# A change to a kernel

A Trainium2 kernel in raw Bass. Each change is traced through the code before it is run; then its result is given, and at the end why.

## The inputs

From the reference program:

~~~python
D_MODEL = 1024
BATCH = 1
SEQ = 512
DEPTH = 1
CHUNK = 64
HEAD_DIM = 64
HA_Q = 8
HA_KV = 2
HA_GROUP = HA_Q // HA_KV
WINDOW = 128
WIN_CHUNKS = WINDOW // CHUNK
HB = 8
B_PAST_CHUNKS = 8
B_BAND = (B_PAST_CHUNKS + 1) * CHUNK
REL_CLIP = 256
T5_BUCKETS = 32
T5_MAX_DIST = 128
N_GROUPS = 4
EXPERTS_PER_GROUP = 8
EXPERT_FF = 256
TOP_K = 2
EPS = 1e-6
NEG = -1e30
N_BRANCH = 2
A_Q = HA_Q * HEAD_DIM
A_KV = HA_KV * HEAD_DIM
B_W = HB * HEAD_DIM
IN_COLS = A_Q + 2 * A_KV + 3 * B_W
SPLITS = (A_Q, A_Q + A_KV, A_Q + 2 * A_KV, A_Q + 2 * A_KV + B_W, A_Q + 2 * A_KV + 2 * B_W)
kernel_name = "hybrid_chunk_causal_swa_sink_relpos_hier_moe"
_drawn_inputs = setup_inputs
def setup_inputs(seed: int = 0) -> dict:
    key = jax.random.key(seed)
    ks = jax.random.split(key, 24)
    f32 = jnp.float32
    nrm = lambda k, shape, scale: jax.random.normal(k, shape, f32) * scale
    L, D = DEPTH, D_MODEL
    return {
        "x": nrm(ks[0], (BATCH, SEQ, D), 1.0),
        "t5_table": nrm(ks[1], (T5_BUCKETS, HA_Q), 0.5),
        "mix_norm_g": 1.0 + nrm(ks[2], (L, D), 0.05),
        "w_in": nrm(ks[3], (L, D, IN_COLS), D ** -0.5),
        "attn_sinks": nrm(ks[4], (L, HA_Q), 0.5),
        "relpos_table": nrm(ks[5], (L, 2 * REL_CLIP + 1, HB), 0.5),
        "w_branch_a": nrm(ks[6], (L, A_Q, D), A_Q ** -0.5),
        "w_branch_b": nrm(ks[7], (L, B_W, D), B_W ** -0.5),
        "w_gate": nrm(ks[8], (L, D, N_BRANCH * D), D ** -0.5),
        "b_gate": nrm(ks[9], (L, N_BRANCH * D), 0.1),
        "w_out": nrm(ks[10], (L, D, D), D ** -0.5),
        "ffn_norm_g": 1.0 + nrm(ks[11], (L, D), 0.05),
        "w_router_group": nrm(ks[12], (L, D, N_GROUPS), D ** -0.5),
        "b_router_group": nrm(ks[13], (L, N_GROUPS), 0.01),
        "w_router_expert": nrm(ks[14], (L, D, N_GROUPS * EXPERTS_PER_GROUP), D ** -0.5),
        "b_router_expert": nrm(ks[15], (L, N_GROUPS * EXPERTS_PER_GROUP), 0.01),
        "w_expert_gate": nrm(ks[16], (L, N_GROUPS, EXPERTS_PER_GROUP, D, EXPERT_FF), D ** -0.5),
        "w_expert_up": nrm(ks[17], (L, N_GROUPS, EXPERTS_PER_GROUP, D, EXPERT_FF), D ** -0.5),
        "w_expert_down": nrm(ks[18], (L, N_GROUPS, EXPERTS_PER_GROUP, EXPERT_FF, D), EXPERT_FF ** -0.5),
        "final_norm_g": 1.0 + nrm(ks[19], (D,), 0.05),
    }
def setup_inputs(seed=0):
    import zlib
    import numpy as np
    out = dict(_drawn_inputs(seed))
    spreads = {}
    factors = {'attn_sinks': 8.0, 'b_gate': 2.931, 'b_router_group': 10.859, 'b_router_expert': 3.198}
    for name, (base, spread) in spreads.items():
        noise = np.random.default_rng([zlib.crc32(name.encode()), seed]).standard_normal(out[name].shape)
        drawn = base * np.exp(spread * noise) if base else spread * noise
        out[name] = __import__('jax').numpy.asarray(drawn.astype(out[name].dtype))
    for name, factor in factors.items():
        out[name] = (out[name] * factor).astype(out[name].dtype)
    return out
~~~

## The kernel

This version passes the check below. Parts that the changes do not touch are left out, as marked.

~~~python
import numpy as np
import concourse.bass as bass
from concourse import mybir
from contextlib import ExitStack
P = 128
D = 1024
S = 512
NT = S // P
KT = D // P
HD = 64
NG, EPG, FF = 4, 8, 256
NE = NG * EPG
NR = NG + NE
EPS = 1e-6
CH = 64
OVF = 16
NCH = NE + OVF
RELMAX = 256
MASK = -8e30
PRE = 50
P_F, P_V, P_GATE, P_BR, P_OUT = 2, 14, 18, 34, 42
EP = 6
SPLIT = 4
RAW = 24
UN = RAW // EP
STEPS = 4
FIRST = RAW - 4
MOE = EP * NE
C_ID, C_II, C_TRI, C_ONE, C_IDX, C_PRI, C_T32, C_PCOL, C_TOK, C_THR, C_ROW, C_W = 0, 128, 192, 320, 448, 480, 512, 592, 593, 600, 608, 672
def build(nc, x_in, pre_w, moe_w, gains, w_router, b_router, b_gate, t5_table, relpos, sinks, cst_in, onehot_in, out):
    f32, f32r, i32 = mybir.dt.float32, mybir.dt.float32r, mybir.dt.int32
    ACT, ALU, AX = mybir.ActivationFunctionType, mybir.AluOpType, mybir.AxisListType.X
    diag_d = nc.dram_tensor("diag_d", [8, 1024], f32).ap()
    h2_d = nc.dram_tensor("h2_d", [S, D], f32).ap()
    y_d = nc.dram_tensor("y_d", [NCH * CH, D], f32).ap()
    with ExitStack() as ctx:
        base = (nc.sbuf_base + 63) // 64 * 64
        ctx.enter_context(nc.sbuf_tensor("arena", [P, (nc.sbuf_usable_end - base) // 4 - 16], f32))
        KB = 1024
        def at(name, shape, dt, kb):
            return nc.alloc_sbuf_tensor_at(name, shape, dt, offset=base + int(kb * KB))
        def sem(name):
            return ctx.enter_context(nc.semaphore(name))
# ... lines 44 to 53 left out
        Z = 103.375
# ... lines 55 to 58 left out
        gate_ab = [at("gate_a", [P, 2, NT, 512], f32, 0), at("gate_b", [P, 2, NT, 512], f32, Z + 16)]
        oT_hi = at("oT_hi", [P, 8, S], f32r, Z + 36)
        oT_lo = at("oT_lo", [P, 8, S], f32r, Z + 52)
        h_tmp = at("h_tmp", [P, 2, D], f32, Z + 36)
# ... lines 63 to 76 left out
        h2 = at("h2", [P, NT, D], f32, Z + 0)
# ... lines 78 to 91 left out
        PRE_SLOT = [(17 + FIRST + (s - PRE) % 4) % RAW for s in range(4)]
        bank = [ctx.enter_context(nc.psum_tensor(f"bank{i}", [P, 512], f32)) for i in range(6)]
        wide = ctx.enter_context(nc.psum_tensor("wide", [P, 1024], f32))
# ... lines 95 to 97 left out
        ss, ms, rstd = small[:, 0:12], small[:, 12:24], small[:, 24:36]
        mhalf = small[:, 36:40]
# ... lines 100 to 106 left out
        cst_in_s, gain_in, tab_in, diag_st, toep_in, bg_in, wr_in, x_back = [
            sem(n) for n in ("cst_in", "gain_in", "tab_in", "diag_st", "toep_in", "bg_in", "wr_in", "x_back")]
        raw_in = [sem(f"raw_in{j}") for j in range(RAW)]
        hi_done, lo_done, lo_pool = sem("hi_done"), sem("lo_done"), sem("lo_pool")
        sumsq, rstd_ok, h_ok, pool_ch, dve_ch = [sem(n) for n in ("sumsq", "rstd_ok", "h_ok", "pool_ch", "dve_ch")]
        tr_ps, tr_hi, tr_lo = sem("tr_ps"), sem("tr_hi"), sem("tr_lo")
        revA_ps, revA_ok, revB_ok = sem("revA_ps"), sem("revA_ok"), sem("revB_ok")
        pe_steps, qkv_ev = sem("pe_steps"), sem("qkv_ev")
# ... lines 115 to 117 left out
        gate_add, gate_ok, mul_ok, merge_ok, x_add = [sem(n) for n in ("gate_add", "gate_ok", "mul_ok", "merge_ok", "x_add")]
# ... lines 119 to 131 left out
        def ge(eng, s, v):
            if not isinstance(v, int) or v > 0:
                eng.wait_ge(s, v)
        def wait_apart(eng, seen, s, v):
            eng.wait_ge(s, v)
            eng.sem_inc(seen, 1)
        def tiles(cols):
            return cols.rearrange("p (i q) -> p i q", i=NT)
        def raw_count(j, rounds):
            pre = len([p for p in range(PRE) if PRE_SLOT[p % 4] == j])
            return 16 * (pre + (j >= FIRST)) + 16 * rounds
        UNITS = [(pr, g, i) for pr in range(8) for g in range(2) for i in range(NT)]
        NU = len(UNITS)
# ... lines 145 to 160 left out
        def _(sp):
            def piece(p, s):
                j = PRE_SLOT[s]
                if not isinstance(p, int) or p >= SPLIT:
                    wait_apart(sp, sp_seen, lo_done, p - 3)
                src = pre_w[p] if isinstance(p, int) else pre_w[bass.ds(p, 1)].rearrange("a p n -> p (a n)")
                sp.dma_start(raw[j][:, :], src).then_inc(raw_in[j], 16)
# ... lines 168 to 176 left out
            sp.dma_start(rel_sb[:, :], relpos).then_inc(tab_in, 16)
            sp.dma_start(nsink[:, 0:8], sinks.partition_broadcast(P)).then_inc(tab_in, 16)
            sp.dma_start(rbias, b_router.partition_broadcast(P)).then_inc(tab_in, 16)
            for p in range(2, 4):
                piece(p, p)
            sp.wait_ge(revA_ok, 1)
            sp.wait_ge(revB_ok, 2)
            sp.dma_start(diag_d, diag[:, :]).then_inc(diag_st, 16)
            sp.wait_ge(diag_st, 16)
            sp.dma_start(biasA[:, :, :], bass.AP(tensor=diag_d.tensor, offset=640,
                                                ap=[[1, P], [1024, 8], [1, 256]])).then_inc(toep_in, 16)
            sp.dma_start(biasB[:, :, :], bass.AP(tensor=diag_d.tensor, offset=0,
                                                ap=[[1, P], [1024, 8], [1, 512]])).then_inc(toep_in, 16)
            piece(4, 0)
            piece(5, 1)
            def bias_in(k):
                sp.dma_start(bg_ab[k][:, :, :].rearrange("p a n -> p (a n)"),
                             b_gate[1024 * k:1024 * k + 1024].partition_broadcast(P)).then_inc(bg_in, 16)
            sp.wait_ge(h_ok, NT)
            bias_in(0)
            with sp.Fori(0, 7) as t:
# ... lines 198 to 208 left out
            def expert_piece(j, e, k):
                src = moe_w[e, k] if isinstance(e, int) else moe_w[bass.ds(e, 1), k].rearrange("a p n -> p (a n)")
                sp.dma_start(raw[j][:, :], src).then_inc(raw_in[j], 16)
            def round_piece(m, u, k):
                if isinstance(m, int) and m == NE - 1:
                    expert_piece(EP * u + k, m, 4 + k)
                else:
                    expert_piece(EP * u + k, m + 1 if k < 4 else m, k)
            def store_y(c, b):
                sp.wait_ge(y_act, c + 1)
                wait_apart(sp, sp_seen, y_dve, c + 1)
                dst = y_d[bass.ds(c * CH, CH)]
                sp.dma_start(dst, y_sb[:, b, :]).then_inc(y_st[b], 16)
# ... lines 222 to 241 left out
            def load_and_store(m, u, last=False):
                for k in range(2 if last else EP):
                    if k < 5:
                        wait_apart(sp, sp_seen, lo_done, m * 5 + (PRE + 4 + k + 1))
                    else:
                        wait_apart(sp, sp_seen, lo_pool, m + 1)
                    round_piece(m + UN, u, k)
                store_y(m, u % 2)
# ... lines 250 to 273 left out
        def _(pool):
            n_ch = [0]
            def link(ins):
                n_ch[0] += 1
                ins.then_inc(pool_ch, 1)
                pool.wait_ge(pool_ch, n_ch[0])
            link(pool.memset(mhalf, -0.5))
            link(pool.memset(zeros[:, :], 0.0))
            pool.dma_start(y_d[NE * CH:NCH * CH].rearrange("(a p) n -> p a n", p=P),
                           zeros[:, :].unsqueeze(1).broadcast_to([P, OVF * CH // P, D])).then_inc(zero_st, 16)
            def rstd_of(n):
                pool.wait_ge(sumsq, 4 * n + 4)
                c = slice(4 * n, 4 * n + 4)
                link(pool.tensor_scalar(ms[:, c], ss[:, c], 1.0 / D, EPS, ALU.mult, ALU.add))
                pool.tensor_tensor(rstd[:, c], ms[:, c], mhalf, ALU.pow).then_inc(rstd_ok, 1)
                pool.wait_ge(rstd_ok, n + 1)
            rstd_of(0)
            pool.wait_ge(toep_in, 32)
            link(pool.memset(biasB[64:128, :, 448:512], MASK))
            link(pool.memset(biasA[64:128, :, 0:64], MASK))
# ... lines 294 to 301 left out
            def gather(c, r):
                pool.tensor_copy(gidx[:, r:r + 1], map_sb[:, bass.ds(c, 1)]).then_inc(gidx_ok, 1)
                wait_apart(pool, pool_seen, gidx_ok, c + 1)
                pool.indirect_dma_start(out=xg[:, r, :], out_offset=None, in_=h2_d,
                                        in_offset=bass.IndirectOffsetOnAxis(ap=gidx[:, r:r + 1], axis=0),
                                        bounds_check=S - 1, oob_is_err=False).then_inc(xg_in[r], 16)
            def last_piece_lo(hi_count, j, s):
                pool.wait_ge(hi_done, hi_count)
                pool.tensor_tensor(w_lo[:, s, :], raw[j][:, :], w_hi[:, s, :].bitcast(f32), ALU.subtract).then_inc(lo_pool, 1)
            for c in range(4):
                gather(c, c)
            def rounds(t, last=False):
                for u in range(UN):
                    m, k = t * UN + u, 1 if last and u == UN - 1 else 5
                    last_piece_lo(m * EP + (PRE + 4 + k + 1), EP * u + k, (PRE + 4 + EP * u + k) % SPLIT)
                    if not last:
                        pool.wait_ge(xt_ps, m + 1)
                        gather(m + 4, u)
# ... lines 320 to 341 left out
        def _(act):
            def hi(n, s, j):
                act.activation(w_hi[:, s, :], raw[j][:, :], ACT.Copy).then_inc(hi_done, 1)
            def pre_hi(p, s, first=False):
                j = PRE_SLOT[s]
                if first:
                    act.wait_ge(raw_in[j], 16)
                else:
                    if isinstance(p, int) and p < 6:
                        act.wait_ge(pe_steps, 8)
                    else:
                        act.wait_ge(pe_steps, p * 4 - 12)
                    act.wait_ge(raw_in[j], p * 4 + (16 - 4 * s) if s < 4 else 0)
                hi(p, s, j)
            def squares(n, i):
                ge(act, sumsq, 4 * n + i)
                act.activation(wide[:, :], x[:, i, :], ACT.Square, accum_out=ss[:, 4 * n + i:4 * n + i + 1]).then_inc(sumsq, 1)
            def tr_evac(n, i, half):
                m = 8 * n + 2 * i + half
                act.wait_ge(tr_ps, m + 1)
                act.activation(hT_hi[:, 4 * half:4 * half + 4, i * P:(i + 1) * P],
                               bank[4 + m % 2][:, :].rearrange("p (k q) -> p k q", k=4), ACT.Copy).then_inc(tr_hi, 1)
            for i in range(NT):
                act.wait_ge(x_in_s[i], 16)
                squares(0, i)
            for p in range(2):
                pre_hi(p, p, first=True)
            act.wait_ge(revA_ps, 1)
            act.activation(diag[:, 640:1024], bank[3][0:8, 0:384], ACT.Copy, scale=8.0).then_inc(revA_ok, 1)
            for p in range(2, 4):
                pre_hi(p, p, first=True)
            for i in range(NT):
                for half in range(2):
                    tr_evac(0, i, half)
            for q in range(2):
                if q == 0:
                    act.wait_ge(pe_steps, 4)
                act.activation(kaT[:, 256 * q:256 * q + 256], bank[0][:, 256 * q:256 * q + 256], ACT.Copy).then_inc(qkv_ev, 1)
            pre_hi(4, 0)
            pre_hi(5, 1)
            for q in range(2):
                act.activation(va[:, 2 * q:2 * q + 2, :], bank[1][:, 256 * q:256 * q + 256].rearrange("p (a n) -> p a n", a=2),
                               ACT.Copy).then_inc(qkv_ev, 1)
            def qk_block(b, flip):
                for f in range(3):
                    pre_hi(b * 4 + (6 + f), (6 + f) % 4)
                for f in range(4):
                    act.wait_ge(pe_steps, b * 16 + (STEPS * (P_F + 3) + f + 1))
                    if flip:
                        dst = tiles(qkT[:, bass.ds(b * 4 + f, 1), :].rearrange("p a n -> p (a n)"))
                        act.activation(dst, tiles(bank[f][:, :])[:, :, ::-1], ACT.Copy).then_inc(qkv_ev, 1)
                    else:
                        act.activation(qkT[:, 4 * b + f, :], bank[f][:, :], ACT.Copy).then_inc(qkv_ev, 1)
                pre_hi(b * 4 + 9, 9 % 4)
# ... lines 396 to 427 left out
            with act.Fori(0, 2) as n:
                for s in range(4):
# ... lines 430 to 432 left out
                    for k in range(2):
                        for i in range(NT):
                            g = gate_ab[k][:, bass.ds(n, 1), i, :].rearrange("p a n -> p (a n)")
                            act.wait_ge(gate_add, n * 4 + (8 * k + i + 1))
                            act.activation(g, g, ACT.Sigmoid).then_inc(gate_ok, 1)
            with act.Fori(0, 2) as n:
                for s in range(4):
                    pre_hi(n * 4 + (38 + s), (38 + s) % 4)
            for i in range(NT):
                for half in range(2):
                    tr_evac(1, i, half)
            for s in range(4):
                pre_hi(46 + s, (46 + s) % 4)
            act.wait_ge(wr_in, 16)
            act.wait_ge(merge_ok, 8)
            act.activation(wrs[:, :, 0:64], wr[:, :, :], ACT.Copy).then_inc(wr_hi_ok, 1)
            for i in range(NT):
                act.wait_ge(x_add, 5 + i)
                squares(1, i)
            for i in range(NT):
                act.wait_ge(h_ok, NT + i + 1)
                act.dma_start(h2_d[i * P:(i + 1) * P], h2[:, i, :]).then_inc(h2_st, 16)
                for half in range(2):
                    tr_evac(2, i, half)
            act.wait_ge(h2_st, 16 * NT)
            act.wait_ge(lgT_ps, 1)
            act.activation(rt2[:, 0:512], bank[7], ACT.Copy).then_inc(lgT_ok, 1)
            for k in range(4):
                act.wait_ge(pe_steps, STEPS * (PRE + k - 3))
                act.wait_ge(raw_in[FIRST + k], raw_count(FIRST + k, 0))
                hi(None, (PRE + k) % SPLIT, FIRST + k)
            act.wait_ge(ex_in, 1)
# ... lines 465 to 469 left out
            def xt_evac(c, b):
                act.wait_ge(xt_ps, c + 1)
                act.activation(xT[:, b, :, 0:CH], bank[4][:, :].rearrange("p (k q) -> p k q", k=KT), ACT.Copy).then_inc(xt_hi, 1)
            def gu_evac(b, used):
                act.wait_ge(moe_used, used)
                act.activation(gu_sb[:, b, :], bank[b][:, :], ACT.Copy).then_inc(gu_ok, 1)
            def sigmoid(c):
                act.wait_ge(h_ps, c + 1)
                act.activation(sg[:, :], bank[2][:, 0:P], ACT.Sigmoid).then_inc(sig_ok, 1)
            def hid_split(c, b):
                act.wait_ge(hid_ok, c + 1)
                hv = hidT[:, b, :, :].rearrange("p f (a c) -> p f a c", a=3)
                src = hid[:, :].rearrange("p (f c) -> p f c", f=2)
                act.activation(hv[:, :, 0, :], src, ACT.Copy)
                act.activation(hv[:, :, 2, :], src, ACT.Copy).then_inc(hid_hi, 1)
            def y_evac(b, used, stored):
                act.wait_ge(moe_used, used)
                ge(act, y_st[b], stored)
                act.activation(y_sb[:, b, 0:512], bank[5][0:CH, :], ACT.Copy).then_inc(y_act, 1)
            def round_hi(m, u, t, k):
                j = EP * u + k
                act.wait_ge(moe_used, m * EP + (k + 1))
                act.wait_ge(raw_in[j], t * 16 + raw_count(j, 1))
                hi(None, (PRE + 4 + j) % SPLIT, j)
# ... lines 494 to 542 left out
        def _(dve):
            n_ch = [0]
            def link(ins):
                n_ch[0] += 1
                ins.then_inc(dve_ch, 1)
                dve.wait_ge(dve_ch, n_ch[0])
            def lo(hi_count, s, j):
                dve.wait_ge(hi_done, hi_count)
                dve.tensor_tensor(w_lo[:, s, :], raw[j][:, :], w_hi[:, s, :].bitcast(f32), ALU.subtract).then_inc(lo_done, 1)
            def pre_lo(p, s):
                lo(p + 1, s, PRE_SLOT[s])
            def tr_lo_of(n, i, half):
                m = 8 * n + 2 * i + half
                dst = slice(4 * half, 4 * half + 4), slice(i * P, (i + 1) * P)
                dve.wait_ge(tr_hi, m + 1)
                dve.tensor_tensor(hT_lo[:, dst[0], dst[1]], bank[4 + m % 2][:, :].rearrange("p (k q) -> p k q", k=4),
                                  hT_hi[:, dst[0], dst[1]].bitcast(f32), ALU.subtract).then_inc(tr_lo, 1)
            def norm(n, i, dst):
                dve.scalar_tensor_tensor(out=dst, in0=x[:, i, :], scalar=rstd[:, 4 * n + i:4 * n + i + 1], in1=gain[:, :],
                                         op0=ALU.mult, op1=ALU.mult).then_inc(h_ok if n < 2 else out_ok, 1)
            dve.wait_ge(tab_in, 80)
            dve.tensor_scalar(diag[:, 255:640], rel_sb[:, 0:385], 8.0, None, ALU.mult).then_inc(revB_ok, 1)
            dve.tensor_scalar(diag[:, 0:255], rel_sb[:, 0:1].broadcast_to([8, 255]), 8.0, None, ALU.mult).then_inc(revB_ok, 1)
            dve.tensor_scalar(nsink[:, 8:16], nsink[:, 0:8], -1.0, None, ALU.mult).then_inc(sink_ok, 1)
            for p in range(2):
                pre_lo(p, p)
            dve.wait_ge(rstd_ok, 1)
            dve.wait_ge(gain_in, 16)
            norm(0, 0, h_tmp[:, 0, :])
            norm(0, 1, h_tmp[:, 1, :])
            for i in range(NT):
                for half in range(2):
                    tr_lo_of(0, i, half)
                if i + 2 < NT:
                    norm(0, i + 2, h_tmp[:, i % 2, :])
            for p in range(2, 6):
                pre_lo(p, p % 4)
            with dve.Fori(0, 4) as b:
                for s in range(4):
                    pre_lo(b * 4 + (6 + s), (6 + s) % 4)
            def gate_bias(k, n, i):
                blk = n if isinstance(n, int) else bass.ds(n, 1)
                sq = (lambda v: v) if isinstance(n, int) else (lambda v: v.rearrange("p a n -> p (a n)"))
                dve.wait_ge(pe_steps, n * 16 + (STEPS * (P_GATE + 8 * k + 3) + i + 1))
                dve.tensor_tensor(sq(gate_ab[k][:, blk, i, :]), bank[i][:, :], sq(bg_ab[k][:, blk, :]), ALU.add).then_inc(gate_add, 1)
# ... lines 588 to 625 left out
                    gate_bias(1, n, i)
                pre_lo(n * 4 + 33, 33 % 4)
            dve.wait_ge(gate_ok, 16)
            with dve.Fori(0, 2) as c:
                for s in range(3):
                    pre_lo(c * 4 + (38 + s), (38 + s) % 4)
                for k in range(2):
                    for i in range(NT):
                        g = gate_ab[k][:, bass.ds(c, 1), i, :].rearrange("p a n -> p (a n)")
                        dve.wait_ge(pe_steps, c * 16 + (STEPS * (P_BR + 1 + 2 * k) + i + 1))
                        dve.tensor_tensor(g, g, bank[4 * k + i][:, :], ALU.mult).then_inc(mul_ok, 1)
                for i in range(NT):
                    g0, g1 = [gate_ab[k][:, bass.ds(c, 1), i, :].rearrange("p a n -> p (a n)") for k in range(2)]
                    dve.wait_ge(mul_ok, c * 8 + (5 + i))
                    dve.tensor_tensor(g0, g0, g1, ALU.add).then_inc(merge_ok, 1)
                pre_lo(c * 4 + 41, 41 % 4)
            for i in range(NT):
                for half in range(2):
                    tr_lo_of(1, i, half)
            for c in range(2):
                if c == 0:
                    for s in range(3):
                        pre_lo(46 + s, (46 + s) % 4)
                    dve.wait_ge(x_back, 16)
                for i in range(NT):
                    dve.wait_ge(pe_steps, STEPS * (P_OUT + 3 + 4 * c) + i + 1)
                    xv = x[:, i, 512 * c:512 * c + 512]
                    dve.tensor_tensor(xv, xv, bank[i][:, :], ALU.add).then_inc(x_add, 1)
                if c == 0:
                    pre_lo(49, 49 % 4)
            dve.wait_ge(wr_hi_ok, 1)
            dve.tensor_tensor(wrs[:, :, 64:128], wr[:, :, :], wrs[:, :, 0:64].bitcast(f32), ALU.subtract).then_inc(wr_lo_ok, 1)
            dve.wait_ge(rstd_ok, 2)
            dve.wait_ge(gain_in, 32)
            for i in range(NT):
                norm(1, i, h2[:, i, :])
                if i >= 1:
                    for half in range(2):
                        tr_lo_of(2, i - 1, half)
            for half in range(2):
                tr_lo_of(2, NT - 1, half)
            def col(a, *dims):
                n = int(np.prod(dims))
                v = rt[:, a:a + n]
                if len(dims) == 2:
                    v = v.rearrange("p (a b) -> p a b", a=dims[0])
                if len(dims) == 3:
                    v = v.rearrange("p (a b c) -> p a b c", a=dims[0], b=dims[1])
                return v
            def over(v, shape):
                return v.unsqueeze(2).broadcast_to(shape)
            L = rt[:, 0:144].rearrange("p (i n) -> p i n", i=NT)
# ... lines 678 to 783 left out
            def round_lo(m, u, k):
                j = EP * u + k
                lo(m * EP + (PRE + 4 + k + 1), (PRE + 4 + j) % SPLIT, j)
            def xt_lo_of(c, b):
                dve.wait_ge(xt_hi, c + 1)
                dve.tensor_tensor(xT[:, b, :, CH:P], bank[4][:, :].rearrange("p (k q) -> p k q", k=KT),
                                  xT[:, b, :, 0:CH].bitcast(f32), ALU.subtract).then_inc(xt_lo, 1)
            def swiglu(c):
                dve.wait_ge(sig_ok, c + 1)
                dve.tensor_tensor(sil[:, :], bank[2][:, 0:P], sg[:, :], ALU.mult).then_inc(sil_ok, 1)
                dve.wait_ge(sil_ok, c + 1)
                dve.tensor_tensor(hid[:, :], bank[2][:, P:2 * P], sil[:, :], ALU.mult).then_inc(hid_ok, 1)
            def hid_lo_of(c, b):
                dve.wait_ge(hid_hi, c + 1)
                hv = hidT[:, b, :, :].rearrange("p f (a c) -> p f a c", a=3)
                dve.tensor_tensor(hv[:, :, 1, :], hid[:, :].rearrange("p (f c) -> p f c", f=2),
                                  hv[:, :, 0, :].bitcast(f32), ALU.subtract).then_inc(hid_lo, 1)
            def y_evac(b, used, stored):
                dve.wait_ge(moe_used, used)
                ge(dve, y_st[b], stored)
                dve.tensor_copy(y_sb[:, b, 512:1024], bank[6][0:CH, :]).then_inc(y_dve, 1)
# ... lines 805 to 836 left out
                    swiglu(v + NE)
                    hid_lo_of(v + NE, 0)
                    y_evac(0, v * EP + (MOE + EP), v * 16 + 16 * (NE // 2))
            for i in range(NT):
                for k in range(2):
                    n = NT * k + i
                    dve.wait_ge(yg_in[n], 16)
                    if k:
                        dve.wait_ge(comb, 2 * i + 1)
                    dve.scalar_tensor_tensor(out=x[:, i, :], in0=y_g[:, k, i, :], scalar=wk[:, n:n + 1], in1=x[:, i, :],
                                             op0=ALU.mult, op1=ALU.add).then_inc(comb, 1)
            dve.wait_ge(rstd_ok, 3)
            dve.wait_ge(gain_in, 48)
            for i in range(NT):
                norm(2, i, x[:, i, :])
        @block.tensor
        def _(pe):
            def mm(dst, lhsT, rhs, first, last):
                return pe.matmul(dst, lhsT, rhs, start=first, stop=last)
            def three(dst, a, b, first, last):
                mm(dst, a[0], b[0], first, False)
                mm(dst, a[0], b[1], False, False)
                return mm(dst, a[1], b[0], False, last)
            def transposes(n, src, i):
                for half in range(2):
                    m = 8 * n + 2 * i + half
                    if m >= 2:
                        pe.wait_ge(tr_lo, m - 1)
                    for k in range(4):
                        ins = pe.transpose(bank[4 + m % 2][:, k * P:(k + 1) * P], src(4 * half + k), ident)
                    ins.then_inc(tr_ps, 1)
            def piece_ready(p):
                pe.wait_ge(hi_done, p + 1)
                pe.wait_ge(lo_done, p + 1)
            def wpiece(s, k, kk, cols):
                n = 1024 // k
                a = slice(kk * n + cols.start, kk * n + cols.stop)
                return w_hi[:, s, a], w_lo[:, s, a]
            def hT(kt, cols):
                return hT_hi[:, kt, cols], hT_lo[:, kt, cols]
            def step_T(s, q, i, acts, kts, banks, kks=(0, 1)):
                for kk in kks:
                    kt = 2 * q + kk
                    ins = three(banks[i][:, :], acts(kt, slice(i * P, (i + 1) * P)), wpiece(s, 2, kk, slice(0, 512)),
                                kt == 0, kt == kts - 1)
                if kk == 1:
                    ins.then_inc(pe_steps, 1)
            def block_T(p0, s0, acts, kts, banks, free):
                for q in range(kts // 2):
                    piece_ready(p0 + q)
                    for i in range(NT):
                        if q == 0:
                            free(i)
                        step_T((s0 + q) % SPLIT, q, i, acts, kts, banks)
            def block_F(p0, s0, free):
                for q in range(4):
                    s = (s0 + q) % SPLIT
                    piece_ready(p0 + q)
                    for f in range(4):
                        if q == 0:
                            free(f)
                        for kk in range(2):
                            kt = 2 * q + kk
                            ins = three(bank[f][:, :], wpiece(s, 2, kk, slice(f * P, (f + 1) * P)), hT(kt, slice(0, S)),
                                        kt == 0, kt == KT - 1)
                        ins.then_inc(pe_steps, 1)
            pe.wait_ge(tab_in, 80)
            mm(bank[3][0:8, 0:384], t5_sb[:, :], onehot[:, :], True, True).then_inc(revA_ps, 1)
            pe.wait_ge(cst_in_s, 16)
            for i in range(NT):
                pe.wait_ge(h_ok, i + 1)
                transposes(0, lambda k: h_tmp[:, i % 2, k * P:(k + 1) * P], i)
            pe.wait_ge(tr_lo, 8)
            piece_ready(1)
            for kt in range(KT):
                ins = three(bank[0][:, :], wpiece(kt // 4, 4, kt % 4, slice(0, P)), hT(kt, slice(0, S)), kt == 0, kt == KT - 1)
                if kt % 2:
                    ins.then_inc(pe_steps, 1)
            for i in range(NT):
                for kt in range(KT):
# ... lines 917 to 957 left out
            with pe.Fori(0, 2) as n:
                block_T(n * 4 + P_GATE + 8, P_GATE % SPLIT, hT, KT, bank, lambda i: pe.wait_ge(gate_add, n * 4 + (i + 5)))
            pe.wait_ge(o_lo, 16)
            oT = lambda base: (lambda kt, cols: (oT_hi[:, base + kt, cols], oT_lo[:, base + kt, cols]))
            for c in range(2):
                if c == 0:
                    pe.wait_ge(gate_add, 16)
                block_T(P_BR + 4 * c, P_BR % SPLIT, oT(0), 4, bank, lambda i: pe.wait_ge(mul_ok, i + 1) if c else None)
                block_T(P_BR + 4 * c + 2, (P_BR + 2) % SPLIT, oT(4), 4, bank[4:8], lambda i: pe.wait_ge(mul_ok, 5 + i) if c else None)
            for i in range(NT):
                pe.wait_ge(merge_ok, 5 + i)
                pe.wait_ge(mul_ok, 16)
                transposes(1, lambda k: gate_ab[0][:, k // 4, i, (k % 4) * P:(k % 4 + 1) * P], i)
            pe.wait_ge(tr_lo, 16)
            for c in range(2):
                block_T(P_OUT + 4 * c, P_OUT % SPLIT, hT, KT, bank, lambda i: pe.wait_ge(x_add, i + 1) if c else None)
            for i in range(NT):
                pe.wait_ge(h_ok, NT + i + 1)
                transposes(2, lambda k: h2[:, i, k * P:(k + 1) * P], i)
            pe.wait_ge(wr_lo_ok, 1)
            pe.wait_ge(tr_lo, 24)
            pe.wait_ge(sumsq, 8)
            for kt in range(KT):
                mm(bank[7], wrs[:, kt, :], hT_hi[:, kt, :], kt == 0, False)
# ... lines 982 to 1003 left out
            def tokens_T(c, r, count):
                if not isinstance(c, int) or c > 0:
                    wait_apart(pe, pe_seen, xt_lo, c)
                wait_apart(pe, pe_seen, xg_in[r], count)
                for k in range(KT):
                    ins = pe.transpose(bank[4][:, k * CH:(k + 1) * CH], xg[:, r, k * P:(k + 1) * P], ident[0:CH, 0:CH])
                ins.then_inc(xt_ps, 1)
            def gate_up(c, b, s0, his, los):
                pe.wait_ge(xt_lo, c + 1)
                for q in range(4):
                    s = (s0 + q) % SPLIT
                    pe.wait_ge(hi_done, his + (q + 1))
                    pe.wait_ge(lo_done, los + (q + 1))
                    for kk in range(2):
                        kt = 2 * q + kk
                        for n, w in enumerate(wpiece(s, 2, kk, slice(0, 512))):
                            ins = mm(bank[b][:, :], xT[:, b, kt, :], w, kt == 0 and n == 0, kt == KT - 1 and n == 1)
                    ins.then_inc(moe_used, 1)
            def add_halves(c, b):
                pe.wait_ge(gu_ok, c + 1)
                for f in range(4):
                    ins = mm(bank[2][:, f * CH:(f + 1) * CH], gu_sb[:, b, f * P:(f + 1) * P], pair, True, True)
                ins.then_inc(h_ps, 1)
# ... lines 1027 to 1048 left out
            def rounds(t, last=False):
                for u in range(UN):
                    m, b, s0, end = t * UN + u, u % 2, (PRE + 4 + EP * u) % SPLIT, last and u == UN - 1
                    if not end:
                        gate_up(m + 1, 1 - b, s0, m * EP + (PRE + 4), m * 5 + (PRE + 4))
                    if not (last and u >= UN - 2):
                        tokens_T(m + 2, (u + 2) % 4, t * 16 + 16 * (1 + (u + 2) // 4))
                    if end:
                        down(m, b, s0, PRE + MOE - 2, PRE + 5 * NE - 1)
                    else:
                        down(m, b, (s0 + 4) % SPLIT, m * EP + (PRE + 8), m * 5 + (PRE + 8))
                        add_halves(m + 1, 1 - b)
# ... lines 1061 to 1096 left out
def kernel(**inputs):
# ... lines 1098 to 1100 left out
    def blocks(w, cols):
        k, n = w.shape
        per = 1024 // cols
        v = w.reshape(k // P // per, per, P, n // cols, cols).transpose(3, 0, 2, 1, 4)
        return v.reshape(-1, P, 1024)
# ... lines 1106 to 1136 left out
    args = [nc.dram_tensor(k, v.shape, mybir.dt.from_np(v.dtype), kind="ExternalInput").ap() for k, v in arrays.items()]
    out = nc.dram_tensor("out", [S, D], mybir.dt.float32, kind="ExternalOutput").ap()
# ... lines 1139 to 1142 left out
~~~

## The check

Each version is built for the chip and then run in the instruction-level simulator with its race detector on. The run must end, and the outputs must be finite and agree with the reference within bounds. A version can fail by a data race, a semaphore race, a deadlock, NaN or inf, wrong values, a read of memory that it has not written, or a refusal by the build. The simulator fills memory that was never written with NaN and refuses most reads of bytes that still belong to an earlier tile.

## Change 1, to the kernel above

~~~diff
--- before.py
+++ after.py
@@ -135,6 +135,8 @@
         def wait_apart(eng, seen, s, v):
             eng.wait_ge(s, v)
             eng.sem_inc(seen, 1)
+        def tr_order(n, i, half):
+            return 8 * n + (NT * half + i if n == 1 else 2 * i + half)
         def tiles(cols):
             return cols.rearrange("p (i q) -> p i q", i=NT)
         def raw_count(j, rounds):
@@ -182,13 +184,13 @@
             sp.wait_ge(revA_ok, 1)
             sp.wait_ge(revB_ok, 2)
             sp.dma_start(diag_d, diag[:, :]).then_inc(diag_st, 16)
+            piece(4, 0)
+            piece(5, 1)
             sp.wait_ge(diag_st, 16)
             sp.dma_start(biasA[:, :, :], bass.AP(tensor=diag_d.tensor, offset=640,
                                                 ap=[[1, P], [1024, 8], [1, 256]])).then_inc(toep_in, 16)
             sp.dma_start(biasB[:, :, :], bass.AP(tensor=diag_d.tensor, offset=0,
                                                 ap=[[1, P], [1024, 8], [1, 512]])).then_inc(toep_in, 16)
-            piece(4, 0)
-            piece(5, 1)
             def bias_in(k):
                 sp.dma_start(bg_ab[k][:, :, :].rearrange("p a n -> p (a n)"),
                              b_gate[1024 * k:1024 * k + 1024].partition_broadcast(P)).then_inc(bg_in, 16)
@@ -279,15 +281,16 @@
                 pool.wait_ge(pool_ch, n_ch[0])
             link(pool.memset(mhalf, -0.5))
             link(pool.memset(zeros[:, :], 0.0))
+            def rstd_of(n):
+                for i in range(NT):
+                    c = slice(4 * n + i, 4 * n + i + 1)
+                    pool.wait_ge(sumsq, 4 * n + i + 1)
+                    link(pool.tensor_scalar(ms[:, c], ss[:, c], 1.0 / D, EPS, ALU.mult, ALU.add))
+                    pool.tensor_tensor(rstd[:, c], ms[:, c], mhalf[:, 0:1], ALU.pow).then_inc(rstd_ok, 1)
+            rstd_of(0)
+            pool.wait_ge(hi_done, 4)
             pool.dma_start(y_d[NE * CH:NCH * CH].rearrange("(a p) n -> p a n", p=P),
                            zeros[:, :].unsqueeze(1).broadcast_to([P, OVF * CH // P, D])).then_inc(zero_st, 16)
-            def rstd_of(n):
-                pool.wait_ge(sumsq, 4 * n + 4)
-                c = slice(4 * n, 4 * n + 4)
-                link(pool.tensor_scalar(ms[:, c], ss[:, c], 1.0 / D, EPS, ALU.mult, ALU.add))
-                pool.tensor_tensor(rstd[:, c], ms[:, c], mhalf, ALU.pow).then_inc(rstd_ok, 1)
-                pool.wait_ge(rstd_ok, n + 1)
-            rstd_of(0)
             pool.wait_ge(toep_in, 32)
             link(pool.memset(biasB[64:128, :, 448:512], MASK))
             link(pool.memset(biasA[64:128, :, 0:64], MASK))
@@ -357,31 +360,32 @@
                 ge(act, sumsq, 4 * n + i)
                 act.activation(wide[:, :], x[:, i, :], ACT.Square, accum_out=ss[:, 4 * n + i:4 * n + i + 1]).then_inc(sumsq, 1)
             def tr_evac(n, i, half):
-                m = 8 * n + 2 * i + half
+                m = tr_order(n, i, half)
                 act.wait_ge(tr_ps, m + 1)
                 act.activation(hT_hi[:, 4 * half:4 * half + 4, i * P:(i + 1) * P],
                                bank[4 + m % 2][:, :].rearrange("p (k q) -> p k q", k=4), ACT.Copy).then_inc(tr_hi, 1)
             for i in range(NT):
                 act.wait_ge(x_in_s[i], 16)
                 squares(0, i)
-            for p in range(2):
-                pre_hi(p, p, first=True)
+            for i in range(NT):
+                for half in range(2):
+                    tr_evac(0, i, half)
+                if 1 <= i < 3:
+                    pre_hi(i - 1, i - 1, first=True)
             act.wait_ge(revA_ps, 1)
             act.activation(diag[:, 640:1024], bank[3][0:8, 0:384], ACT.Copy, scale=8.0).then_inc(revA_ok, 1)
             for p in range(2, 4):
                 pre_hi(p, p, first=True)
-            for i in range(NT):
-                for half in range(2):
-                    tr_evac(0, i, half)
             for q in range(2):
                 if q == 0:
                     act.wait_ge(pe_steps, 4)
                 act.activation(kaT[:, 256 * q:256 * q + 256], bank[0][:, 256 * q:256 * q + 256], ACT.Copy).then_inc(qkv_ev, 1)
-            pre_hi(4, 0)
-            pre_hi(5, 1)
+            act.wait_ge(pe_steps, 8)
             for q in range(2):
                 act.activation(va[:, 2 * q:2 * q + 2, :], bank[1][:, 256 * q:256 * q + 256].rearrange("p (a n) -> p a n", a=2),
                                ACT.Copy).then_inc(qkv_ev, 1)
+            pre_hi(4, 0)
+            pre_hi(5, 1)
             def qk_block(b, flip):
                 for f in range(3):
                     pre_hi(b * 4 + (6 + f), (6 + f) % 4)
@@ -435,21 +439,25 @@
                             g = gate_ab[k][:, bass.ds(n, 1), i, :].rearrange("p a n -> p (a n)")
                             act.wait_ge(gate_add, n * 4 + (8 * k + i + 1))
                             act.activation(g, g, ACT.Sigmoid).then_inc(gate_ok, 1)
-            with act.Fori(0, 2) as n:
-                for s in range(4):
-                    pre_hi(n * 4 + (38 + s), (38 + s) % 4)
-            for i in range(NT):
-                for half in range(2):
-                    tr_evac(1, i, half)
-            for s in range(4):
-                pre_hi(46 + s, (46 + s) % 4)
+            for p in range(38, 43):
+                pre_hi(p, p % 4)
+            for i in range(NT):
+                tr_evac(1, i, 0)
+            for p in range(43, 47):
+                pre_hi(p, p % 4)
+            for i in range(NT):
+                tr_evac(1, i, 1)
             act.wait_ge(wr_in, 16)
             act.wait_ge(merge_ok, 8)
             act.activation(wrs[:, :, 0:64], wr[:, :, :], ACT.Copy).then_inc(wr_hi_ok, 1)
-            for i in range(NT):
-                act.wait_ge(x_add, 5 + i)
-                squares(1, i)
-            for i in range(NT):
+            for p in range(47, 50):
+                pre_hi(p, p % 4)
+            act.wait_ge(x_add, 5)
+            squares(1, 0)
+            for i in range(NT):
+                if i + 1 < NT:
+                    act.wait_ge(x_add, 6 + i)
+                    squares(1, i + 1)
                 act.wait_ge(h_ok, NT + i + 1)
                 act.dma_start(h2_d[i * P:(i + 1) * P], h2[:, i, :]).then_inc(h2_st, 16)
                 for half in range(2):
@@ -458,7 +466,7 @@
             act.wait_ge(lgT_ps, 1)
             act.activation(rt2[:, 0:512], bank[7], ACT.Copy).then_inc(lgT_ok, 1)
             for k in range(4):
-                act.wait_ge(pe_steps, STEPS * (PRE + k - 3))
+                act.wait_ge(pe_steps, STEPS * PRE)
                 act.wait_ge(raw_in[FIRST + k], raw_count(FIRST + k, 0))
                 hi(None, (PRE + k) % SPLIT, FIRST + k)
             act.wait_ge(ex_in, 1)
@@ -552,7 +560,7 @@
             def pre_lo(p, s):
                 lo(p + 1, s, PRE_SLOT[s])
             def tr_lo_of(n, i, half):
-                m = 8 * n + 2 * i + half
+                m = tr_order(n, i, half)
                 dst = slice(4 * half, 4 * half + 4), slice(i * P, (i + 1) * P)
                 dve.wait_ge(tr_hi, m + 1)
                 dve.tensor_tensor(hT_lo[:, dst[0], dst[1]], bank[4 + m % 2][:, :].rearrange("p (k q) -> p k q", k=4),
@@ -560,21 +568,22 @@
             def norm(n, i, dst):
                 dve.scalar_tensor_tensor(out=dst, in0=x[:, i, :], scalar=rstd[:, 4 * n + i:4 * n + i + 1], in1=gain[:, :],
                                          op0=ALU.mult, op1=ALU.mult).then_inc(h_ok if n < 2 else out_ok, 1)
+            dve.wait_ge(gain_in, 16)
+            for i in range(2):
+                dve.wait_ge(rstd_ok, i + 1)
+                norm(0, i, h_tmp[:, i, :])
+            for i in range(NT):
+                for half in range(2):
+                    tr_lo_of(0, i, half)
+                if i + 2 < NT:
+                    dve.wait_ge(rstd_ok, i + 3)
+                    norm(0, i + 2, h_tmp[:, i % 2, :])
+                if i >= 2:
+                    pre_lo(i - 2, i - 2)
             dve.wait_ge(tab_in, 80)
             dve.tensor_scalar(diag[:, 255:640], rel_sb[:, 0:385], 8.0, None, ALU.mult).then_inc(revB_ok, 1)
             dve.tensor_scalar(diag[:, 0:255], rel_sb[:, 0:1].broadcast_to([8, 255]), 8.0, None, ALU.mult).then_inc(revB_ok, 1)
             dve.tensor_scalar(nsink[:, 8:16], nsink[:, 0:8], -1.0, None, ALU.mult).then_inc(sink_ok, 1)
-            for p in range(2):
-                pre_lo(p, p)
-            dve.wait_ge(rstd_ok, 1)
-            dve.wait_ge(gain_in, 16)
-            norm(0, 0, h_tmp[:, 0, :])
-            norm(0, 1, h_tmp[:, 1, :])
-            for i in range(NT):
-                for half in range(2):
-                    tr_lo_of(0, i, half)
-                if i + 2 < NT:
-                    norm(0, i + 2, h_tmp[:, i % 2, :])
             for p in range(2, 6):
                 pre_lo(p, p % 4)
             with dve.Fori(0, 4) as b:
@@ -626,38 +635,44 @@
                     gate_bias(1, n, i)
                 pre_lo(n * 4 + 33, 33 % 4)
             dve.wait_ge(gate_ok, 16)
-            with dve.Fori(0, 2) as c:
-                for s in range(3):
-                    pre_lo(c * 4 + (38 + s), (38 + s) % 4)
+            for c in range(2):
+                pre_lo(4 * c + 38, 38 % 4)
+                if c == 1:
+                    for i in range(NT):
+                        tr_lo_of(1, i, 0)
+                pre_lo(4 * c + 39, 39 % 4)
                 for k in range(2):
+                    if k == 1:
+                        pre_lo(4 * c + 40, 40 % 4)
                     for i in range(NT):
-                        g = gate_ab[k][:, bass.ds(c, 1), i, :].rearrange("p a n -> p (a n)")
-                        dve.wait_ge(pe_steps, c * 16 + (STEPS * (P_BR + 1 + 2 * k) + i + 1))
+                        g = gate_ab[k][:, c, i, :]
+                        dve.wait_ge(pe_steps, 16 * c + STEPS * (P_BR + 1 + 2 * k) + i + 1)
                         dve.tensor_tensor(g, g, bank[4 * k + i][:, :], ALU.mult).then_inc(mul_ok, 1)
-                for i in range(NT):
-                    g0, g1 = [gate_ab[k][:, bass.ds(c, 1), i, :].rearrange("p a n -> p (a n)") for k in range(2)]
-                    dve.wait_ge(mul_ok, c * 8 + (5 + i))
-                    dve.tensor_tensor(g0, g0, g1, ALU.add).then_inc(merge_ok, 1)
-                pre_lo(c * 4 + 41, 41 % 4)
-            for i in range(NT):
-                for half in range(2):
-                    tr_lo_of(1, i, half)
-            for c in range(2):
-                if c == 0:
-                    for s in range(3):
-                        pre_lo(46 + s, (46 + s) % 4)
-                    dve.wait_ge(x_back, 16)
-                for i in range(NT):
-                    dve.wait_ge(pe_steps, STEPS * (P_OUT + 3 + 4 * c) + i + 1)
-                    xv = x[:, i, 512 * c:512 * c + 512]
-                    dve.tensor_tensor(xv, xv, bank[i][:, :], ALU.add).then_inc(x_add, 1)
-                if c == 0:
-                    pre_lo(49, 49 % 4)
+                        if k == 1:
+                            dve.wait_ge(mul_ok, 8 * c + 5 + i)
+                            dve.tensor_tensor(gate_ab[0][:, c, i, :], gate_ab[0][:, c, i, :], g, ALU.add).then_inc(merge_ok, 1)
+                pre_lo(4 * c + 41, 41 % 4)
+            def add_out(c, i):
+                dve.wait_ge(pe_steps, STEPS * (P_OUT + 4) + 4 * i + 4 if c else STEPS * (P_OUT + 3) + i + 1)
+                xv = x[:, i, 512 * c:512 * c + 512]
+                dve.tensor_tensor(xv, xv, bank[i][:, :], ALU.add).then_inc(x_add, 1)
+            pre_lo(46, 46 % 4)
+            for i in range(NT):
+                tr_lo_of(1, i, 1)
+            pre_lo(47, 47 % 4)
+            pre_lo(48, 48 % 4)
+            dve.wait_ge(x_back, 16)
+            for i in range(NT):
+                add_out(0, i)
+            pre_lo(49, 49 % 4)
             dve.wait_ge(wr_hi_ok, 1)
             dve.tensor_tensor(wrs[:, :, 64:128], wr[:, :, :], wrs[:, :, 0:64].bitcast(f32), ALU.subtract).then_inc(wr_lo_ok, 1)
-            dve.wait_ge(rstd_ok, 2)
             dve.wait_ge(gain_in, 32)
-            for i in range(NT):
+            add_out(1, 0)
+            for i in range(NT):
+                if i < 3:
+                    add_out(1, i + 1)
+                dve.wait_ge(rstd_ok, NT + i + 1)
                 norm(1, i, h2[:, i, :])
                 if i >= 1:
                     for half in range(2):
@@ -837,18 +852,18 @@
                     swiglu(v + NE)
                     hid_lo_of(v + NE, 0)
                     y_evac(0, v * EP + (MOE + EP), v * 16 + 16 * (NE // 2))
-            for i in range(NT):
-                for k in range(2):
+            dve.wait_ge(gain_in, 48)
+            for i in range(NT + 1):
+                for k in range(2 if i < NT else 0):
                     n = NT * k + i
                     dve.wait_ge(yg_in[n], 16)
                     if k:
                         dve.wait_ge(comb, 2 * i + 1)
                     dve.scalar_tensor_tensor(out=x[:, i, :], in0=y_g[:, k, i, :], scalar=wk[:, n:n + 1], in1=x[:, i, :],
                                              op0=ALU.mult, op1=ALU.add).then_inc(comb, 1)
-            dve.wait_ge(rstd_ok, 3)
-            dve.wait_ge(gain_in, 48)
-            for i in range(NT):
-                norm(2, i, x[:, i, :])
+                if i >= 1:
+                    dve.wait_ge(rstd_ok, 2 * NT + i)
+                    norm(2, i - 1, x[:, i - 1, :])
         @block.tensor
         def _(pe):
             def mm(dst, lhsT, rhs, first, last):
@@ -857,9 +872,9 @@
                 mm(dst, a[0], b[0], first, False)
                 mm(dst, a[0], b[1], False, False)
                 return mm(dst, a[1], b[0], False, last)
-            def transposes(n, src, i):
-                for half in range(2):
-                    m = 8 * n + 2 * i + half
+            def transposes(n, src, i, halves=(0, 1)):
+                for half in halves:
+                    m = tr_order(n, i, half)
                     if m >= 2:
                         pe.wait_ge(tr_lo, m - 1)
                     for k in range(4):
@@ -881,13 +896,14 @@
                                 kt == 0, kt == kts - 1)
                 if kk == 1:
                     ins.then_inc(pe_steps, 1)
-            def block_T(p0, s0, acts, kts, banks, free):
+            def block_T(p0, s0, acts, kts, banks, free, between=lambda q: None):
                 for q in range(kts // 2):
                     piece_ready(p0 + q)
                     for i in range(NT):
                         if q == 0:
                             free(i)
                         step_T((s0 + q) % SPLIT, q, i, acts, kts, banks)
+                    between(q)
             def block_F(p0, s0, free):
                 for q in range(4):
                     s = (s0 + q) % SPLIT
@@ -900,12 +916,12 @@
                             ins = three(bank[f][:, :], wpiece(s, 2, kk, slice(f * P, (f + 1) * P)), hT(kt, slice(0, S)),
                                         kt == 0, kt == KT - 1)
                         ins.then_inc(pe_steps, 1)
+            pe.wait_ge(cst_in_s, 16)
+            for i in range(NT):
+                pe.wait_ge(h_ok, i + 1)
+                transposes(0, lambda k: h_tmp[:, i % 2, k * P:(k + 1) * P], i)
             pe.wait_ge(tab_in, 80)
             mm(bank[3][0:8, 0:384], t5_sb[:, :], onehot[:, :], True, True).then_inc(revA_ps, 1)
-            pe.wait_ge(cst_in_s, 16)
-            for i in range(NT):
-                pe.wait_ge(h_ok, i + 1)
-                transposes(0, lambda k: h_tmp[:, i % 2, k * P:(k + 1) * P], i)
             pe.wait_ge(tr_lo, 8)
             piece_ready(1)
             for kt in range(KT):
@@ -959,19 +975,38 @@
                 block_T(n * 4 + P_GATE + 8, P_GATE % SPLIT, hT, KT, bank, lambda i: pe.wait_ge(gate_add, n * 4 + (i + 5)))
             pe.wait_ge(o_lo, 16)
             oT = lambda base: (lambda kt, cols: (oT_hi[:, base + kt, cols], oT_lo[:, base + kt, cols]))
+            merged_T = lambda i, half: transposes(1, lambda k: gate_ab[0][:, k // 4, i, (k % 4) * P:(k % 4 + 1) * P], i, (half,))
+            def later_halves(q):
+                if q == 0:
+                    for i in range(NT):
+                        pe.wait_ge(merge_ok, 5 + i)
+                        pe.wait_ge(mul_ok, 16)
+                        merged_T(i, 1)
+                if q == 1:
+                    pe.wait_ge(tr_lo, 16)
+            pe.wait_ge(gate_add, 16)
+            def first_halves(q):
+                if q == 0:
+                    for i in range(NT):
+                        pe.wait_ge(merge_ok, i + 1)
+                        merged_T(i, 0)
             for c in range(2):
-                if c == 0:
-                    pe.wait_ge(gate_add, 16)
-                block_T(P_BR + 4 * c, P_BR % SPLIT, oT(0), 4, bank, lambda i: pe.wait_ge(mul_ok, i + 1) if c else None)
+                block_T(P_BR + 4 * c, P_BR % SPLIT, oT(0), 4, bank, lambda i: pe.wait_ge(mul_ok, i + 1) if c else None,
+                        between=first_halves if c else lambda q: None)
+                if c:
+                    pe.wait_ge(tr_lo, 12)
                 block_T(P_BR + 4 * c + 2, (P_BR + 2) % SPLIT, oT(4), 4, bank[4:8], lambda i: pe.wait_ge(mul_ok, 5 + i) if c else None)
-            for i in range(NT):
-                pe.wait_ge(merge_ok, 5 + i)
-                pe.wait_ge(mul_ok, 16)
-                transposes(1, lambda k: gate_ab[0][:, k // 4, i, (k % 4) * P:(k % 4 + 1) * P], i)
-            pe.wait_ge(tr_lo, 16)
-            for c in range(2):
-                block_T(P_OUT + 4 * c, P_OUT % SPLIT, hT, KT, bank, lambda i: pe.wait_ge(x_add, i + 1) if c else None)
-            for i in range(NT):
+            pe.wait_ge(mul_ok, 12)
+            block_T(P_OUT, P_OUT % SPLIT, hT, KT, bank, lambda i: None, between=later_halves)
+            piece_ready(PRE - 1)
+            for i in range(NT):
+                pe.wait_ge(x_add, i + 1)
+                for q in range(4):
+                    step_T((P_OUT + 4 + q) % SPLIT, q, i, hT, KT, bank)
+                if i >= 2:
+                    pe.wait_ge(h_ok, NT + i - 1)
+                    transposes(2, lambda k: h2[:, i - 2, k * P:(k + 1) * P], i - 2)
+            for i in range(2, NT):
                 pe.wait_ge(h_ok, NT + i + 1)
                 transposes(2, lambda k: h2[:, i, k * P:(k + 1) * P], i)
             pe.wait_ge(wr_lo_ok, 1)
~~~

### Trace

1. Hunks in order.
 - `tr_order`: transpose number m for hT_hi/hT_lo, banks 4 and 5, tr_ps/tr_hi/tr_lo; group n=1 becomes half-major.
 - SP: pieces 4 and 5 issued ahead of the diag_st wait.
 - Pool: rstd per column (rstd_ok +4 per n); the y_d zero fill moves behind hi_done 4.
 - ACT: start order, va before `pre_hi(4, 0)`, split evacuation of group 1, wrs before pieces 47..49, squares(1, i) interleaved, expert hi waits `STEPS * PRE`.
 - DVE: start order, unrolled branch loop, `add_out`, norm(1), norm(2) per tile.
 - PE: `between` hooks, `first_halves`, `later_halves`, i-major second output block, transposes(2) mixed in.

2. Start, deadlock question. ACT does four squares (sumsq 4), then `tr_evac(0, 0, 0)` on tr_ps 1. Pool gives rstd_ok 1..4. DVE waits gain_in 16, rstd_ok 1, norms; PE at h_ok 1 transposes. DVE i=0: tr_lo 1, 2, then rstd_ok 3, norm(0, 2) into h_tmp[0]; PE has read that slot, as tr_hi 2 follows tr_ps 2. At i=2 DVE needs hi_done 1, which ACT makes after its i=1 evacuations; at i=3 hi_done 2, made after i=2. Then PE does revA, ACT diag, DVE revB. SP meets lo_done 1 and 2 for pieces 4 and 5. Pool's hi_done 4 needs pieces 2 and 3, issued before SP's revA_ok wait. No cycle.

3. Does bank 3 lose an order, with revA now read after the evacuations? PE reaches the P_F block only through `piece_ready(2)`, hi_done 3, and ACT's `pre_hi(2)` is behind the bank[3] activation on its strict FIFO. The va copies have an explicit `act.wait_ge(pe_steps, 8)` in place of the one inside `pre_hi(4, 0)`. Bank 3 stays ordered.

4. rstd. The removed waits are sumsq 4n+4 and Pool's own `rstd_ok, n + 1`. Each `ms[:, c]` is linked before pow reads it; the next trip uses another column. DVE waits 1..4, 5..8 (`NT + i + 1`) and 9..12 (`2 * NT + i`, i=1..4): they match 12 increments. pool_ch gains three links per call, counted by n_ch. Whether any left-out line waits on pool_ch with a fixed number (originally masks at 4 and 5, now 7 and 8) cannot be seen; `link` itself waits only on Pool.

5. Branch blocks, counts: piece p ends at pe_steps 4p+4. DVE c=0: pre_lo(38) needs ACT's pe_steps 140 (piece 34), 39 needs 144, muls k=0 at 141..144, pre_lo(40) needs 148, muls k=1 at 149..152, each followed by a merge on mul_ok 5+i. PE runs pieces 34..37 without waiting on 38, so this flows. PE piece 38 then finishes at 156, and `first_halves` needs merge_ok 1..4, all from c=0.

6. Are banks 4 and 5 free for `first_halves`? i=0: m=8, bank 4; merge_ok 1 follows DVE's read of bank 4. i=1: m=9, bank 5, merge_ok 2 follows its read. i=2: m=10, tr_lo 9. ACT reaches tr_evac after pre_hi(42) (pe_steps 156, met before the hook). DVE reaches tr_lo(1, i, 0) after pre_lo(42). PE's `tr_lo, 12` protects both banks before piece 40 writes them, and mul_ok 5+i (old k=1 reads) covers 6 and 7. The source `gate_ab[0][:, 0, i]` is the merged c=0 half, untouched by c=1.

7. c=1: pre_lo(43) needs ACT's pe_steps 160, piece 39, whose own readiness (lo_done 40) came in c=0. k=0 muls 157..160, pre_lo(44) at 164, k=1 muls 165..168, merges on mul_ok 13..16, pre_lo(45) at 168. mul_ok 12 frees banks 0..3 for P_OUT. Piece 42 reads hT kt 0, 1, covered by tr_lo 12.

8. `later_halves(0)`: m=12..15, merge_ok 5+i, mul_ok 16 (all k=1 bank reads done). ACT does pre_hi(46) first (pe_steps 172, piece 42 done), then evacuates hT_hi[4:8]; DVE does pre_lo(46), then tr_lo. PE's piece 43 reads kt 2, 3, disjoint from kt 4..7; tr_lo 16 stands before piece 44. Half 1 uses k//4 = 1, the c=1 columns. No overlap.

9. ACT then waits wr_in and does wrs, then pre_hi(47) at 176. Who issues wr is left out, so whether SP can do so before lo_done 48 is unseen; nothing printed makes it depend on that. pre_hi(48) at 180 and (49) at 184 wait pieces 44, 45, whose lo values are ready. DVE add_out(0, i) at 181..184, after x_back.

10. Second output block: `piece_ready(49)` gives lo_done 50. i=0 adds four steps, 188; `STEPS * (P_OUT + 4) + 4 * i + 4` is 188, 192, 196, 200. Slots (46+q)%4 match pieces 46..49, and bank i waits x_add i+1. Since every slot is used until i=3, the expert hi wait of 200 is the needed one.

11. Cycle among DVE, ACT and PE at the tail? DVE: add_out(1, 0) makes x_add 5; add_out(1, 1) makes 6; norm(1, 0) on rstd_ok 5 from squares(1, 0). ACT does squares(1, 1) before h_ok 5. PE after i=2 steps (196) waits h_ok 5, transposes m=16, 17 (tr_lo 15, 16). DVE add_out(1, 2) needs only 196, norm(1, 1) needs rstd_ok 6, then tr_lo 17, 18. PE i=3 reaches 200, h_ok 6, m=18 on tr_lo 17. DVE norm(1, 2) needs squares(1, 2), after ACT's tr_evac(2, 0), fed. The last trips 2 and 3 come from the following loop. It ends.

12. Does tr_evac(2, 0) overwrite hT that PE still reads? It writes columns of token tile 0 only; `step_T` for i=3 reads columns 384:512, and tiles 0..2 were multiplied before that transpose. The Trainium skill's TensorE page states that matmuls complete in program order, so tr_ps covers those reads. squares write `wide` while P_OUT uses banks 0..3 and transposes 4, 5; the bank[7] matmul keeps `sumsq, 8`.

13. norm(2, i-1): rstd_ok 2NT+i chains comb, squares, Pool. The ACT wait before squares(2, i) is left out; a per-tile comb wait is needed for the loop to advance. `mhalf[:, 0:1]` is a plain SBUF operand of the same [P, 1] shape.

14. Moved reads. rel_sb, onehot and t5_sb are now read after hT and h_tmp are written; their addresses are left out. h2 at Z to Z+16 KB is now written while PE runs the last tiles; transposes(2) already alternated hT writes with h2 writes, which fits separate buffers, while the addresses that would prove it are left out.

15. Weighing: every printed count closes. The riskiest new access is tr_evac(2, i) into hT_hi during the output block, closed by the i-major order and ACT's wait on tr_ps, which PE's transposes give behind the steps of i. What remains is unseen aliasing, a fixed pool_ch wait, or an all-tiles comb wait. A pass is forecast.

Verdict before the run: it passes the check (chance of passing: 75 in 100).

### Result

The version passed the check.

## Why change 1 passed

A near version read memory that it had not written, or went out of bounds:

~~~text
RuntimeError: Attempt to read data for psum tensor bank1 (id: 2) accessed memory that's partially uninitialized
~~~

From that version to this one:

~~~diff
--- before.py
+++ after.py
@@ -381,4 +381,5 @@
                     act.wait_ge(pe_steps, 4)
                 act.activation(kaT[:, 256 * q:256 * q + 256], bank[0][:, 256 * q:256 * q + 256], ACT.Copy).then_inc(qkv_ev, 1)
+            act.wait_ge(pe_steps, 8)
             for q in range(2):
                 act.activation(va[:, 2 * q:2 * q + 2, :], bank[1][:, 256 * q:256 * q + 256].rearrange("p (a n) -> p a n", a=2),
~~~

The place where the change could most easily break is the value path on ACT. The earlier order put `pre_hi(4, 0)` and `pre_hi(5, 1)` between the kaT and va copies, and for an integer p below 6, without `first=True`, `pre_hi` does `act.wait_ge(pe_steps, 8)`. That wait also stood ahead of the va copies out of `bank[1]`. Moving both calls behind va takes it away.

What is left before va is `act.wait_ge(pe_steps, 4)`, taken at q == 0 for `bank[0]`. The kaT product accounts for exactly four increments: eight kt trips, `if kt % 2: ins.then_inc(pe_steps, 1)`. So 4 says nothing about `bank[1]`; its matmuls follow, partly left out, likely bringing steps 5 to 8.

The near version differs by one line and fails with "psum tensor bank1 (id: 2) accessed memory that's partially uninitialized". The reader is likely the va activation, since the message names no instruction. The explicit `act.wait_ge(pe_steps, 8)` restores the wait. The rule, that an engine's read needs a wait on the producer's completion, is in the PSUM page of the Trainium skill; the count comes from the code. The pass settles nothing about the chip.

The trace in hindsight. The forecast was right. Step 3 decided it: "The va copies have an explicit `act.wait_ge(pe_steps, 8)`" is the line the near version lacks. The closing step named another place, tr_evac(2, i) into hT_hi, as riskiest; its reasoning there holds, but no run shows that place breaking.

Recounted: 156 after piece 38, 141 to 144 and 165 to 168 for the multiplies, 181 to 184 and 188 to 200 for `add_out`, masks at pool_ch 7 and 8.

Steps 4, 9, 13 and 14 rested on left-out lines: fixed pool_ch waits, the wr load, the comb wait before squares, the addresses. The result settles these doubts for the simulator only.

To carry over. When a helper call that contains a semaphore wait moves behind other instructions on its engine, list what stood after that wait and check that each PSUM read left in front still waits for its own producer's count.
